# A change to a kernel

A Trainium2 kernel in raw Bass. Each change is traced through the code before it is run; then its result is given, and at the end why.

## The inputs

From the reference program:

~~~python
D_MODEL = 1024
BATCH = 1
SEQ = 256
DEPTH = 2
HEAD_DIM = 64
ROPE_THETA = 10000.0
Q_BLOCK = 128
MLA_HEADS = 4
MLA_NOPE = 64
MLA_ROPE = 32
MLA_V = 64
MLA_Q_LORA = 256
MLA_KV_LORA = 128
MOBA_HEADS = 6
MOBA_BLOCK = 256
MOBA_TOPK = 3
MOBA_Q_CHUNK = 32
DIL_HEADS = 6
DIL_PAIRS = ((128, 1), (512, 4), (2048, 16))
MLA_W = MLA_HEADS * MLA_V
MOBA_W = MOBA_HEADS * HEAD_DIM
DIL_W = DIL_HEADS * HEAD_DIM
MIX_W = MLA_W + MOBA_W + DIL_W
SPLITS = (MLA_Q_LORA, MLA_KV_LORA, MLA_ROPE, 3 * MOBA_W, 3 * DIL_W)
N_IN = sum(SPLITS)
N_EXPERTS = 64
N_GROUPS = 8
EXP_PER_GROUP = N_EXPERTS // N_GROUPS
TOP_K = 2
D_EXPERT = 256
MOE_BLOCK = 128
ALPHA = (2 * DEPTH) ** 0.25
BETA = (8 * DEPTH) ** -0.25
LN_EPS = 1e-5
RMS_EPS = 1e-6
kernel_name = "hymba_mla_moba_dilated_grouped_moe"
_drawn_inputs = setup_inputs
def setup_inputs(seed: int = 0) -> dict:
    key = jax.random.key(seed)
    ks = jax.random.split(key, 17)
    def nrm(k, shape, scale):
        return jax.random.normal(k, shape, jnp.float32) * scale
    x = nrm(ks[0], (BATCH, SEQ, D_MODEL), 1.0)
    col = jnp.concatenate([
        jnp.ones((MLA_Q_LORA + MLA_KV_LORA + MLA_ROPE + 2 * MOBA_W,), jnp.float32),
        jnp.full((MOBA_W,), BETA, jnp.float32),
        jnp.ones((2 * DIL_W,), jnp.float32),
        jnp.full((DIL_W,), BETA, jnp.float32)])
    w_in = nrm(ks[1], (DEPTH, D_MODEL, N_IN), D_MODEL ** -0.5) * col
    mla_q_norm = 1.0 + nrm(ks[2], (DEPTH, MLA_Q_LORA), 0.02)
    mla_w_uq = nrm(ks[3], (DEPTH, MLA_Q_LORA, MLA_HEADS * (MLA_NOPE + MLA_ROPE)), MLA_Q_LORA ** -0.5)
    mla_kv_norm = 1.0 + nrm(ks[4], (DEPTH, MLA_KV_LORA), 0.02)
    kv_col = jnp.tile(jnp.concatenate([jnp.ones((MLA_NOPE,), jnp.float32), jnp.full((MLA_V,), BETA, jnp.float32)]), MLA_HEADS)
    mla_w_ukv = nrm(ks[5], (DEPTH, MLA_KV_LORA, MLA_HEADS * (MLA_NOPE + MLA_V)), MLA_KV_LORA ** -0.5) * kv_col
    w_out = nrm(ks[6], (DEPTH, MIX_W, D_MODEL), MIX_W ** -0.5 * BETA)
    ln1_g = 1.0 + nrm(ks[7], (DEPTH, D_MODEL), 0.02)
    ln1_b = nrm(ks[8], (DEPTH, D_MODEL), 0.02)
    router_w = nrm(ks[9], (D_MODEL, N_EXPERTS), D_MODEL ** -0.5)
    router_b = nrm(ks[10], (N_EXPERTS,), 0.01)
    moe_w1 = nrm(ks[11], (DEPTH, N_EXPERTS, D_MODEL, D_EXPERT), D_MODEL ** -0.5)
    moe_w3 = nrm(ks[12], (DEPTH, N_EXPERTS, D_MODEL, D_EXPERT), D_MODEL ** -0.5)
    moe_w2 = nrm(ks[13], (DEPTH, N_EXPERTS, D_EXPERT, D_MODEL), D_EXPERT ** -0.5 * BETA)
    ln2_g = 1.0 + nrm(ks[14], (DEPTH, D_MODEL), 0.02)
    ln2_b = nrm(ks[15], (DEPTH, D_MODEL), 0.02)
    return {"x": x, "w_in": w_in, "mla_q_norm": mla_q_norm, "mla_w_uq": mla_w_uq,
            "mla_kv_norm": mla_kv_norm, "mla_w_ukv": mla_w_ukv, "w_out": w_out,
            "ln1_g": ln1_g, "ln1_b": ln1_b, "router_w": router_w, "router_b": router_b,
            "moe_w1": moe_w1, "moe_w3": moe_w3, "moe_w2": moe_w2,
            "ln2_g": ln2_g, "ln2_b": ln2_b}
def setup_inputs(seed=0):
    import zlib
    import numpy as np
    out = dict(_drawn_inputs(seed))
    spreads = {}
    factors = {'mla_q_norm': 8.0, 'mla_kv_norm': 8.0}
    for name, (base, spread) in spreads.items():
        noise = np.random.default_rng([zlib.crc32(name.encode()), seed]).standard_normal(out[name].shape)
        drawn = base * np.exp(spread * noise) if base else spread * noise
        out[name] = __import__('jax').numpy.asarray(drawn.astype(out[name].dtype))
    for name, factor in factors.items():
        out[name] = (out[name] * factor).astype(out[name].dtype)
    return out
~~~

## The kernel

This version passes the check below. Parts that the changes do not touch are left out, as marked.

~~~python
import numpy as np
DEPTH, SEQ, DM = 2, 256, 1024
P = 128
NT = SEQ // P
ROPE_THETA = 10000.0
MLA_HEADS, NOPE, ROPE, VDIM = 4, 64, 32, 64
Q_LORA, KV_LORA = 256, 128
HEADS, HD = 6, 64
GW = HEADS * HD
N_IN = Q_LORA + KV_LORA + ROPE + 6 * GW
QK = NOPE + ROPE
DC = DM // P
NE, NG, EPG, FE, TOP_K = 64, 8, 8, 256, 2
# ... lines 14 to 30 left out
def shape_constants():
# ... lines 32 to 38 left out
    for name, dim in (("64", HD), ("32", ROPE)):
        inv = np.float32(ROPE_THETA) ** (-np.arange(0, dim, 2, dtype=np.float32) / np.float32(dim))
        ang = np.arange(SEQ, dtype=np.float32)[:, None] * inv.astype(np.float32)[None, :]
        for fn, v in (("cos", np.cos(ang)), ("sin", np.sin(ang)), ("nsin", -np.sin(ang))):
            parts[fn + name] = v.reshape(NT, P, dim // 2).transpose(1, 0, 2).reshape(P, -1)
# ... lines 44 to 51 left out
    at, n = {}, 0
    for name, v in parts.items():
        at[name] = (n, v.shape[1])
        n += v.shape[1]
    return np.concatenate([np.asarray(v, np.float32) for v in parts.values()], 1), at
def program(nc, a, consts, const_at, out):
    import concourse.bass as bass
    from concourse import mybir
    from contextlib import ExitStack
    F, I32 = mybir.dt.float32, mybir.dt.int32
    ALU, ACT = mybir.AluOpType, mybir.ActivationFunctionType
    X = mybir.AxisListType.X
    w_in = a["w_in"].rearrange("l (h p c) n -> l p h c n", h=2, c=4)
    w_out = a["w_out"].rearrange("l (c p) n -> l p c n", p=P)
    w1 = a["moe_w1"].rearrange("l e (p c) f -> (l e) p (c f)", c=DC)
    w3 = a["moe_w3"].rearrange("l e (p c) f -> (l e) p (c f)", c=DC)
    w2 = a["moe_w2"].rearrange("l e (p c) d -> (l e) p (c d)", c=2)
    w1_pair = a["moe_w1"].rearrange("l (g z) (p c) f -> (l g) (z p) (c f)", z=2, c=2 * DC)
    w3_pair = a["moe_w3"].rearrange("l (g z) (p c) f -> (l g) (z p) (c f)", z=2, c=2 * DC)
    w2_pair = a["moe_w2"].rearrange("l (g z) (p c) d -> (l g) (z p) (c d)", z=2, c=4)
    x_in = a["x"].rearrange("b (t p) d -> p (b t) d", p=P)
    x_out = out.rearrange("b (t p) d -> p (b t) d", p=P)
    ctx = ExitStack()
    with ctx:
        def sb(name, cols, dt=F):
            return ctx.enter_context(nc.sbuf_tensor(name, [P, cols], dt))
        CT = sb("constants", consts.shape[1])
        x = sb("x", NT * DM)[:, :].rearrange("p (t d) -> p t d", t=NT)
        small = sb("small", 448)
        iters = sb("iters", 1, I32)
        w13_even = sb("w13_even", NB * W13)
        w2_even = sb("w2_even", NB * W2)
        w13_mem = sb("w13_odd", NB * W13)
        w2_mem = sb("w2_odd", NB * W2)
        moe_mem = sb("moe", 4096)
        def w13_views(mem):
            return [mem[:, k * W13:(k + 1) * W13].rearrange("p (m c f) -> p m c f", m=2, c=DC) for k in range(NB)]
        def w2_views(mem):
            return [mem[:, k * W2:(k + 1) * W2].rearrange("p (c d) -> p c d", c=2) for k in range(NB)]
        def pair_views(mem):
            return [mem[:, q * 2 * W2:(q + 1) * 2 * W2].rearrange("p (c d) -> p c d", c=4) for q in range(NB // 2)]
        def w13_pair_views(mem):
            return [mem[:, q * 2 * W13:(q + 1) * 2 * W13].rearrange("p (m c f) -> p m c f", m=2, c=2 * DC)
                    for q in range(NB // 2)]
        w2_pairs = [pair_views(w2_even), pair_views(w2_mem)]
        w13_pairs = [w13_pair_views(w13_even), w13_pair_views(w13_mem)]
        w13_slots = [w13_views(w13_even), w13_views(w13_mem)]
        w2_slots = [w2_views(w2_even), w2_views(w2_mem)]
        at = [None, 0]
        def within(mem):
            at[:] = [mem, 0]
        def part(n):
            v = at[0][:, at[1]:at[1] + n]
            at[1] += n
            assert at[1] <= at[0].shape[1], at
            return v
        def w_block(n):
# ... lines 109 to 170 left out
        ez, sg, sbias, v1, key = [part(NT * NE).rearrange("p (t e) -> p t e", t=NT) for i in range(5)]
        top8 = part(NT * NG * 8).rearrange("p (t g k) -> p t g k", t=NT, g=NG)
        g2, gw = [part(NT * NG).rearrange("p (t g) -> p t g", t=NT) for i in range(2)]
        ew = part(NT * NE).rearrange("p (t e) -> p t e", t=NT)
        find_one, find_mem = part(8), part(4 * 8)
        find_two = find_mem.rearrange("p (a b) -> p a b", a=4)[:, :, 0:2]
        assert at[1] <= DM
        def const(name, lo=0, hi=None):
            o, n = const_at[name]
            return CT[:, o + lo:o + (n if hi is None else hi)]
        ident = const("ident")
        PLAIN = MLA_HEADS * NOPE
        def turned(ap, t):
            return ap[:, t, PLAIN:].rearrange("p (h d) -> p h d", h=MLA_HEADS)
        ms, rstd = small[:, 0:8], small[:, 8:16]
        mean_var = small[:, 16:20].rearrange("p (t v) -> p t v", t=NT)
        stats = small[:, 20:56].rearrange("p (t i s) -> p t i s", t=NT, i=3)
        sumsq = small[:, 56:60]
        g_q, g_kv = small[:, 60:62], small[:, 62:63]
        red = small[:, 64:76]
        neg_max, row_sum, inv_sum = small[:, 80:112], small[:, 112:144], small[:, 144:176]
        kr = small[:, 176:240].rearrange("p (t d) -> p t d", t=NT)
        router_bias, logit_bias = small[:, 240:304], small[:, 304:368]
        g_cols = small[:, 368:384].rearrange("p (v c) -> p v c", v=2)
        r_cols = small[:, 384:400].rearrange("p (v c) -> p v c", v=2)
        n2_cols = small[:, 400:416].rearrange("p (v c) -> p v c", v=2)
        pair_cols = small[:, 416:448].rearrange("p (v c) -> p v c", v=2)
        shift = small[:, 76:78]
        bank = [ctx.enter_context(nc.psum_tensor(f"bank{i}", [P, 512], F)) for i in range(8)]
        q_bank, r_bank, t_bank = [[bank[i] for i in of] for of in ((2, 1, 0), (3, 0, 1), (0, 2, 0))]
        turn_bank = [bank[i] for i in (4, 5, 4, 5, 7, 7, 7, 7)]
        score_bank, pT_bank, o_bank = [bank[i] for i in (2, 3, 6, 7)], bank[4:6], bank[6]
        mix_bank = [bank[0:2], bank[2:4]]
        first_bank = [bank[2], bank[3], bank[1][:, 2 * P:], bank[0][:, 2 * P:]]
        Y = [[bank[4 + 2 * t + n] for n in range(2)] for t in range(NT)]
        class Signal:
            def __init__(self, name, per_layer=0, start=0):
                self.sem, self.per_layer = ctx.enter_context(nc.semaphore(name)), per_layer
                self.start = start
        ident_in, consts_in, router_in = Signal("ident_in"), Signal("consts_in"), Signal("router_in", 2 * 16)
        cols_in = Signal("norm_columns_in", 10 * 16)
        passed = Signal("passed")
        x_loaded = [Signal(f"x_loaded{t}") for t in range(NT)]
        stored = Signal("stored")
        quarter_in = [Signal(f"block_0_quarter_{q}_in", 16) for q in range(2)]
        block_in = [Signal(f"block_{b}_in", (32 if b else 16)) for b in range(7)]
        w_out_in = [Signal(f"w_out_half{h}_in", 16) for h in range(2)]
        mla_w_in = Signal("mla_weights_in", 8 * 16)
        ln_in = Signal("ln2_scales_in", 2 * 16)
        w13_in = [[Signal(f"w13_{parity}_in{k}") for k in range(NB)] for parity in ("even", "odd")]
        w2_in = [[Signal(f"w2_{parity}_in{k}") for k in range(NB)] for parity in ("even", "odd")]
        small_set, warm_set = Signal("small_set"), Signal("warm_set")
        x_ready = Signal("x_ready", 4)
        xT_psum, xT_dve, xT_act = Signal("xT_psum", 9), Signal("xT_dve", 3), Signal("xT_act", 8)
        h_psum, h_act = Signal("h_psum", 2), Signal("h_act", 2)
        x_sums, w_sums, prod, copied, comb = (
            Signal("x_sums", 4), Signal("w_sums", 12), Signal("qkv_products", 21), Signal("qkv_copies", 9),
            Signal("qkv_results", 11))
        roped_ok = Signal("roped_ok", 8)
        ropT_psum, ropT_sb = Signal("ropT_psum", 8), Signal("ropT_sb", 8)
        pow_in, pow_out = Signal("pow_in", 5), Signal("pow_out", 5)
        c_norm, cT_psum, cT_sb = Signal("c_norm", 1), Signal("cT_psum", 1), Signal("cT_sb", 1)
        up_psum, up_act, up_dve = Signal("up_psum", 4), Signal("up_act", 4), Signal("up_dve", 2)
        upT_psum, upT_sb = Signal("upT_psum", 2), Signal("upT_sb", 2)
        s_psum, s_masked, e_done = Signal("s_psum", 16), Signal("s_masked", 16), Signal("e_done", 16)
        p_done, pT_psum, pT_sb = Signal("p_done", 16), Signal("pT_psum", 16), Signal("pT_sb", 16)
        o_psum, o_sb = Signal("o_psum", PAIRS), Signal("o_sb", PAIRS)
        mix_psum = Signal("mix_psum", 5)
        sums_ok, sums_psum = Signal("router_sums", 1), Signal("router_sums_psum", 1)
# ... lines 240 to 246 stand in the diff
        gate_first = Signal("first_gate_matrix_used", 1)
        first_mid, first_late = Signal("first_batch_mid", 1), Signal("first_batch_late", 1)
        first_begin_sb, first_mid_sb = Signal("first_batch_begin_sb", 1), Signal("first_batch_mid_sb", 1)
        gathered = Signal("gathered_first_half"), Signal("gathered_second_half")
        part_psum, part_dve, part_act = Signal("part_psum", start=2 * NB), Signal("part_dve"), Signal("part_act")
        gu_psum, eg_ok, hn_ok = Signal("gu_psum"), Signal("eg_ok"), Signal("hn_ok")
        gated_ok, scT_psum, scT_sb = Signal("gated_ok"), Signal("scT_psum"), Signal("scT_sb")
        hT_psum, hT_sb = Signal("hT_psum"), Signal("hT_sb")
        y2_psum, y2_dve, y2_act, y_added = (
            Signal("y2_psum", start=2), Signal("y2_dve"), Signal("y2_act"), Signal("y_added", start=NT))
        pool_step = Signal("pool_step", POOL_STEPS)
        w2_last_in = [[Signal(f"w2_last_part{i}_row{c}_in", 16) for c in range(2)] for i in range(3)]
        shift_ok, n2_ready = Signal("n2_shift_ok", 2), Signal("n2_ready", 4)
        out_dve, out_act, out_psum = Signal("out_dve"), Signal("out_act"), Signal("out_psum")
        centered, stretch_ok = Signal("centered"), Signal("stretch_diagonal_ok")
        y2_part, y_third_sb = Signal("y2_last_parts_psum", 2), Signal("y_last_third_part_sb", 1)
        y_part, third_summed = Signal("y_last_parts_added", 4), Signal("y_last_third_part_summed", 2)
        w1_last_in, gate_part_psum = Signal("w1_last_in", 16), Signal("gate_part_psum", 1)
        gate_part_sb, gate_psum = Signal("gate_part_sb", 1), Signal("gate_psum", 1)
        dve_step, dve_batch_step = Signal("dve_step"), Signal("dve_batch_step")
        def after(eng, l, sig, n):
            eng.wait_ge(sig.sem, l * sig.per_layer + (n + sig.start))
        def plain(eng):
            eng.sem_inc(passed.sem, 1)
# ... lines 271 to 282 left out
        def _(sp):
# ... lines 284 to 286 left out
            for l in range(DEPTH):
# ... lines 288 to 377 left out
                after(sp, l, z_psum, 2)
# ... lines 379 to 434 left out
        def _(pool):
            nc.gpsimd.memset(small[:, 0:8], 1.0).then_inc(small_set.sem, 1)
# ... lines 437 to 439 left out
            for l in range(DEPTH):
# ... lines 441 to 456 left out
                def total(first, out):
                    plink(first)
                    a0 = fold_mem[0]
                    plink(pt(a0[:, 0:2, :], a0[:, 0:2, :], a0[:, 2:4, :], ALU.add))
                    return pt(out, a0[:, 0, :], a0[:, 1, :], ALU.add)
# ... lines 462 to 464 left out
                plink(total(pt(fold_mem[0], fold_mem[0], fold_mem[1], ALU.add), fold_mem[1][:, 0, :]))
# ... lines 466 to 468 left out
                total(pt(fold_mem[0], router[:, 0:4, :], router[:, 4:8, :], ALU.add), fold_mem[0][:, 0, :]).then_inc(sums_ok.sem, 1)
# ... lines 470 to 475 left out
        def _(pe):
# ... lines 477 to 492 left out
            for l in range(DEPTH):
# ... lines 494 to 781 left out
                def route(t, chunks, copied):
                    after(pe, l, xT_act, copied)
                    if t == 1 and chunks[0] == 0:
                        after(pe, l, z_lin, 1)
# ... lines 786 to 788 left out
                    if c == DC - 1:
                        last.then_inc(z_psum.sem, 1)
# ... lines 791 to 832 left out
                def gather_first(t):
                    for c in range(DC):
                        if c == 6:
                            after(pe, l, *((routed, 1) if t else (z_lin, 2)))
# ... lines 837 to 892 left out
                def up_gate(j, parity, k, seen):
                    b = b0 + (j + parity)
                    pe.wait_ge(w13_in[parity][k].sem, (b0 + j) * 8 + (seen - 16 * l * (parity and k == NB - 1)))
                    w = w13_slots[parity][k]
                    if k >= 2:
                        pe.wait_ge((part_dve if k % 2 == 0 else part_act).sem, b * 2 + 1)
                    for c in range(DC):
                        if k == 0 and c == 4:
                            pe.wait_ge(xg_act.sem, b + 1)
                        q = c % 4
                        last = mm(bank[k % 2][BLK * q:BLK * (q + 1), :], xg[:, c, BLK * k:BLK * (k + 1)],
                                  w[:, :, c, :], start=c < 4, stop=c >= 4)
                    last.then_inc(part_psum.sem, 1)
# ... lines 906 to 966 left out
                                          w2_pairs[parity][q][rows, c, 512 * h:512 * h + 512], start=c == 0, stop=c == 3)
                    last.then_inc(y2_psum.sem, 1)
                def down(parity, c, lo, hi, to):
                    for k in range(NB):
                        last = mm(to[BLK * k:BLK * (k + 1), 0:hi - lo], hT[:, c, BLK * k:BLK * (k + 1)],
                                  w2_slots[parity][k][:, c, lo:hi], start=c == 0, stop=c == 1)
                    return last
                def add_rows(t, lo, hi, start=False):
                    h = lo // 512
                    return mm(Y[t][h][:, lo - 512 * h:hi - 512 * h], scatter[:, t * P:(t + 1) * P], y_rows[:, lo:hi],
                              start=start, stop=True, skip_group_check=True)
                def all_down(j, parity):
                    pe.wait_ge(w2_in[parity][0].sem, (b0 + j) * 8 + (16 - 16 * l * parity))
                    pe.wait_ge(w2_in[parity][2].sem, (b0 + j) * 8 + (16 - 16 * l * parity))
                    for k in (1, 3):
                        pe.wait_ge(w2_in[parity][k].sem, 16 * (l + 1))
                    for h in range(2):
                        down(parity, 0, 512 * h, 512 * h + 512, bank[h])
                        last = down(parity, 1, 512 * h, 512 * h + 512, bank[h])
                    last.then_inc(y2_psum.sem, 1)
                def add_all(first=False):
                    for t in range(NT):
                        start = first and t == 1
                        add_rows(t, 0, 512, start)
                        add_rows(t, 512, 1024, start).then_inc(y_added.sem, 1)
# ... lines 992 to 1001 stand in the diff
                    pe.wait_ge(gated_ok.sem, b0 + 1)
                    turn_gated(bank[1])
                    gather(b0 + 1)
                    pe.wait_ge(scT_sb.sem, b0 + 1)
                    turn_hidden(b0)
                    all_down(0, 0)
                    pe.wait_ge(y2_dve.sem, b0 + 1)
                    pe.wait_ge(y2_act.sem, b0 + 1)
                    add_all(True)
                def batch(j, parity, seen=None, pairs=True, next_pairs=True, seeds=False):
                    b = b0 + (j + parity)
                    pe.wait_ge(xg_dve.sem, b + 1)
                    if seen is None:
                        for q in range(NB // 2):
                            up_gate_pair(j, parity, q)
                    else:
                        for k in range(NB):
                            up_gate(j, parity, k, seen)
                    pe.wait_ge(part_dve.sem, b * 2 + 2)
                    pe.wait_ge(part_act.sem, b * 2 + 2)
                    fold(bank[0], slice(0, 2 * FE)).then_inc(gu_psum.sem, 1)
                    pe.wait_ge(gated_ok.sem, b + 1)
                    turn_gated(bank[1])
                    (gather_pairs if next_pairs else gather)(b + 1)
# ... lines 1026 to 1039 left out
                def last_batch(j):
                    b = b0 + (j + 1)
                    pe.wait_ge(xg_dve.sem, b + 1)
                    for k in range(NB - 1):
                        up_gate(j, 1, k, 48 + 32 * l)
# ... lines 1045 to 1106 left out
        def _(v):
            base = v.alloc_register("dve_batches")
            v.reg_mov(base, 0)
            tt, ts, stt = nc.vector.tensor_tensor, nc.vector.tensor_scalar, nc.vector.scalar_tensor_tensor
# ... lines 1111 to 1113 left out
            def link(ins):
                steps[0] += 1
                ins.then_inc(dve_step.sem, 1)
                v.wait_ge(dve_step.sem, steps[0])
            for l in range(DEPTH):
# ... lines 1119 to 1121 left out
                def copy_xT(t):
# ... lines 1123 to 1128 left out
                    for h, cols in ((0, (0, 1)), (1, (0, 1))) if t == 0 else ((0, (0, 1, 2, 3)),):
                        after(v, l, xT_psum, 2 * t + h + 1)
                        for c in cols:
                            last = ts(xT[:, 4 * h + c, t * P:(t + 1) * P], bank[2 * h if t == 0 else 2][:, c * P:(c + 1) * P],
                                      n2_cols[:, 0, 4 * h + c:4 * h + c + 1], n2_cols[:, 1, 4 * h + c:4 * h + c + 1],
                                      ALU.mult, ALU.add)
                        last.then_inc(xT_dve.sem, 1)
                def finish_rows(t):
                    after(v, l, xT_psum, 2 * t + 2)
                    after(v, l - 1, ln_in, 32)
                    for v_, op in ((0, ALU.mult), (1, ALU.add)):
# ... lines 1140 to 1144 left out
                        if v_ == 0:
                            link(last)
                def rope(dst, src, tmp, cos, sin, nsin):
                    tt(tmp[:, :, 0, :], src[:, :, 1, :], nsin, ALU.mult)
                    link(tt(tmp[:, :, 1, :], src[:, :, 0, :], sin, ALU.mult))
                    link(tt(dst, src, cos, ALU.mult))
                    return tt(dst, dst, tmp, ALU.add)
# ... lines 1152 to 1158 left out
                def combine(n, p, need, copies, to, one, other):
                    after(v, l, prod, 7 * p + need)
                    after(v, l, copied, 3 * p + copies)
                    signal(tt(to, one, other[:, 0:GW], ALU.add), comb, 4 * p + n)
# ... lines 1163 to 1195 left out
                def squares(t):
                    after(v, l, h_act, t + 1)
                    for i, (o, n) in enumerate(((0, Q_LORA), (Q_LORA, KV_LORA))):
                        link(nc.vector.tensor_tensor_reduce(
                            out=rot[:, 0:n], in0=c0[:, t, o:o + n], in1=c0[:, t, o:o + n], scale=1.0, scalar=0.0,
                            op0=ALU.mult, op1=ALU.add, accum_out=sumsq[:, 2 * i + t:2 * i + t + 1]))
                after(v, l, xT_dve, 3)
                after(v, l, xT_act, 3)
                signal(tt(s1, quarter_rows(1, lower), quarter_rows(1, upper), ALU.add), x_sums, 1)
# ... lines 1205 to 1211 left out
                ts(ms[:, 0:2], sumsq[:, 0:2], 1.0 / Q_LORA, RMS_EPS, ALU.mult, ALU.add)
                ts(ms[:, 2:4], sumsq[:, 2:4], 1.0 / KV_LORA, RMS_EPS, ALU.mult, ALU.add).then_inc(pow_in.sem, 1)
# ... lines 1214 to 1216 left out
                for t in range(NT):
                    for i, (o, n) in enumerate(((0, Q_LORA), (Q_LORA, KV_LORA))):
                        last = ts(c0[:, t, o:o + n], c0[:, t, o:o + n], rstd[:, 2 * i + t:2 * i + t + 1], None, ALU.mult)
# ... lines 1220 to 1223 left out
                for t in range(NT):
                    link(rope(halves(kr[:, t, :], 1, ROPE // 2), halves(c0[:, t, Q_LORA + KV_LORA:C0], 1, ROPE // 2),
# ... lines 1226 to 1239 left out
                def mask(n):
                    scale = (QK if n < MLA_HEADS else HD) ** -0.5
# ... lines 1242 to 1245 left out
                    for t, (lo, hi) in enumerate(((0, P), (P, SK))):
                        last = nc.vector.tensor_tensor_reduce(
                            out=probs[n % PROBS][:, lo:hi], in0=score_bank[n if n < MLA_HEADS else n % 2][:, lo:hi],
                            in1=const(mask, P if t == 0 else 0, SEQ),
                            scale=-scale, scalar=3e38, op0=ALU.add, op1=ALU.min,
                            accum_out=neg_max[:, 2 * n + t:2 * n + t + 1])
                    last.then_inc(s_masked.sem, 1)
                def scale_probs(n):
                    after(v, l, e_done, n + 1)
                    link(nc.vector.reciprocal(inv_sum[:, 2 * n:2 * n + 2], row_sum[:, 2 * n:2 * n + 2]))
                    for t, (lo, hi) in enumerate(((0, P), (P, SK))):
                        last = ts(probs[n % PROBS][:, lo:hi], probs[n % PROBS][:, lo:hi],
# ... lines 1258 to 1310 left out
                if l:
                    finish_rows(0)
                after(v, l, sums_psum, 1)
                stt(out=router, in0=bank[7][:, 0:NE].unsqueeze(1).broadcast_to([P, DC, NE]), scalar=-1.0 / DM, in1=router,
                    op0=ALU.mult, op1=ALU.add).then_inc(router_ok.sem, 1)
                nc.vector.tensor_copy(logit_bias, bank[7][:, NE:2 * NE]).then_inc(logit_bias_ok.sem, 1)
                def add_part(t, i, cols, source):
                    after(v, l, mix_psum, 2 * t + i + 1)
                    after(v, l, x_ready, 2 * t + 2)
                    signal(stt(out=zb[t][:, cols], in0=x[:, t, cols], scalar=float(ALPHA), in1=source,
                               op0=ALU.mult, op1=ALU.add), z_ready, 2 * t + i + 1)
                    return nc.vector.bn_stats(stats[:, t, i, :], zb[t][:, cols])
                def add_mix(t, h):
                    return add_part(t, h, slice(h * 512, (h + 1) * 512), mix_bank[t][h][:, :])
                def add_quarter(q):
                    return add_part(1, q - 1, slice(q * 256, (q + 1) * 256), (bank[3], bank[6])[q - 2][:, 0:256])
                def moments(t, o, eps, parts=2):
                    link(nc.vector.bn_aggr(mean_var[:, t, :], stats[:, t, 0:parts, :].rearrange("p i s -> p (i s)")))
                    ts(ms[:, o:o + 1], mean_var[:, t, 1:2], eps, None, ALU.add).then_inc(pow_in.sem, 1)
                def scores(t):
                    after(v, l, pow_out, 2 + t)
                    link(ts(shift[:, t:t + 1], mean_var[:, t, 0:1], rstd[:, 4 + t:5 + t], -1.0, ALU.mult, ALU.mult))
                    after(v, l, z_psum, t + 1)
                    after(v, l, logit_bias_ok, 1)
                    signal(stt(out=ez[:, t, :], in0=bank[0][:, t * NE:(t + 1) * NE], scalar=rstd[:, 4 + t:5 + t],
# ... lines 1336 to 1344 stand in the diff
                    link(last)
                def select(t):
                    link(tt(g2[:, t, :], top8[:, t, :, 0], top8[:, t, :, 1], ALU.add))
                    link(nc.vector.tensor_reduce(find_one[:, 0:1], g2[:, t, :], X, ALU.max))
                    link(nc.vector.match_replace(gw[:, t, :], find_one, g2[:, t, :], BIG))
                    link(stt(out=v1[:, t, :].rearrange("p (g e) -> p g e", g=NG),
                             in0=gw[:, t, :].unsqueeze(2).broadcast_to([P, NG, EPG]), scalar=-NEG,
                             in1=sbias[:, t, :].rearrange("p (g e) -> p g e", g=NG), op0=ALU.subtract, op1=ALU.min))
                    link(nc.vector.max(find_mem[:, 0:8], v1[:, t, :]))
                    link(nc.vector.match_replace(ew[:, t, :], find_two, v1[:, t, :], BIG))
                    signal(ts(key[:, t, :], ew[:, t, :], BIG, None, ALU.is_equal), picked, t + 1)
                def weigh_scores(t):
                    link(tt(gate[:, t, :], sg[:, t, :], key[:, t, :], ALU.mult))
                def sum_inverse(t):
                    link(nc.vector.tensor_reduce(red[:, 2 + t:3 + t], gate[:, t, :], X, ALU.add))
                    link(nc.vector.reciprocal(red[:, 4 + t:5 + t], red[:, 2 + t:3 + t]))
                def scale_gates(t):
                    link(ts(gate[:, t, :], gate[:, t, :], red[:, 4 + t:5 + t], 1.0 / ALPHA, ALU.mult, ALU.mult))
                def choose_tile(e, t):
                    here = pos[:, t, bass.ds(e * NB, NB)].unsqueeze(2).broadcast_to([P, NB, BLK])
                    return tt(chosen[:, t, :].rearrange("p (k s) -> p k s", k=NB),
                              const("slot").unsqueeze(1).broadcast_to([P, NB, BLK]), here, ALU.is_equal)
                def place(t):
                    after(v, l, rank_psum, t + 1)
                    link(stt(out=pos[:, t, :], in0=bank[1][:, t * NE:(t + 1) * NE], scalar=1.0, in1=key[:, t, :],
                             op0=ALU.add, op1=ALU.mult))
# ... lines 1371 to 1376 left out
                def weigh(e, b):
# ... lines 1378 to 1382 left out
                    ts(here, here, -float(BLK), None, ALU.add).then_inc(gated_ok.sem, 1)
                    v.wait_ge(gated_ok.sem, b + 1)
                def copy_gathered(g, pairs=False):
                    v.wait_ge(gathered[0].sem, g + 1)
                    if pairs:
                        for c in range(DC):
                            last = ts(xg_pair[:, c, :], bank[2][:, 64 * c:64 * c + 64], pair_cols[:, 0, c:c + 1],
                                      pair_cols[:, 1, c:c + 1], ALU.mult, ALU.add)
                        last.then_inc(xg_dve.sem, 1)
                        return
                    for c in range(4):
                        last = ts(xg[:, c, :], bank[2][:, c * P:(c + 1) * P], g_cols[:, 0, c:c + 1], g_cols[:, 1, c:c + 1],
                                  ALU.mult, ALU.add)
                    last.then_inc(xg_dve.sem, 1)
                for h in range(2):
                    link(add_mix(0, h))
                moments(0, 4, LN_EPS)
                link(nc.vector.memset(find_one, BIG))
                link(nc.vector.memset(find_mem, BIG))
# ... lines 1402 to 1406 left out
                link(add_mix(1, 0))
                signal(place(0), chosen_first, 1)
                link(add_quarter(2))
                link(add_quarter(3))
# ... lines 1411 to 1420 left out
                link(nc.vector.tensor_reduce(red[:, 0:1], bank[0][:, 2 * NE:3 * NE], X, ALU.max))
                link(ts(v1[:, 0, 0:MAX_ROUNDS - 1], const("thresholds"), red[:, 0:1], None, ALU.is_lt))
                link(nc.vector.tensor_reduce(red[:, 1:2], v1[:, 0, 0:MAX_ROUNDS - 1], X, ALU.add))
                signal(ts(iters[:, :], red[:, 1:2], float(BATCHES), float(BATCHES - 2), ALU.mult, ALU.add), routed, 1)
                after(v, l, cols_in, 160)
                def scale_first(c):
                    return ts(xg[:, c, :], first_bank[c // 2][:, c % 2 * P:(c % 2 + 1) * P], g_cols[:, 0, c:c + 1],
                              g_cols[:, 1, c:c + 1], ALU.mult, ALU.add)
# ... lines 1429 to 1435 left out
                def batch(j, last_of_all, e_next, first=False, pairs=False, w13_pairs=False, next_pairs=False,
# ... lines 1437 to 1454 left out
                    stt(out=eg, in0=eg, scalar=1.0, in1=gate_in, op0=ALU.add, op1=ALU.mult).then_inc(dve_batch_step.sem, 1)
# ... lines 1456 to 1475 left out
                    if seeds:
                        after(v, l, seed_psum, 2)
                        for c in range(4):
                            last = ts(seed_mem[1][:, c, :], bank[2][:, c * P:(c + 1) * P], g_cols[:, 0, c:c + 1],
                                      g_cols[:, 1, c:c + 1], ALU.mult, ALU.add)
# ... lines 1481 to 1490 left out
                def deviation(t):
                    after(v, l, pow_out, 4 + t)
                    ts(shift[:, t:t + 1], mean_var[:, t, 0:1], rstd[:, 6 + t:7 + t], -1.0, ALU.mult, ALU.mult
# ... lines 1494 to 1505 left out
                link(part_sums(0, 2))
                moments(0, 6, LN_EPS / ALPHA ** 2, 3)
                v.wait_ge(y_added.sem, b1 * NT + 2)
                link(part_sums(1, 2))
                if l < DEPTH - 1:
                    deviation(0)
                moments(1, 7, LN_EPS / ALPHA ** 2, 3)
                if l < DEPTH - 1:
                    deviation(1)
                else:
                    after(v, l, ln_in, 32)
                    for t in range(NT):
                        for h in range(2):
                            cols = slice(h * 512, (h + 1) * 512)
                            stt(out=x[:, t, cols], in0=Y[t][h][:, :], scalar=mean_var[:, t, 0:1], in1=ln2_gb[:, 0, cols],
                                op0=ALU.subtract, op1=ALU.mult).then_inc(centered.sem, 1)
                    v.wait_ge(centered.sem, 4)
                    after(v, l, pow_out, 5)
                    stt(out=x[:, 1, 512:], in0=x[:, 1, 512:], scalar=rstd[:, 7:8], in1=ln2_gb[:, 1, 512:],
                        op0=ALU.mult, op1=ALU.add).then_inc(out_dve.sem, 1)
        @block.scalar
        def _(act):
            base = act.alloc_register("act_batches")
            act.reg_mov(base, 0)
            fn = nc.scalar.activation
            act.dma_start(CT[:, 0:P], consts[:, 0:P]).then_inc(ident_in.sem, 16)
            act.wait_ge(small_set.sem, 1)
            def copy(dst, src):
                return fn(dst, src, ACT.Copy)
            copy(small[:, 8:16], small[:, 0:8])
            for l in range(DEPTH):
                def copy_xT(t, g, n):
                    after(act, l, xT_psum, n)
                    copy(xT[:, 4 * g:4 * g + 4, t * P:(t + 1) * P],
                         bank[2 * t + g][:, :].rearrange("p (c t) -> p c t", c=4)).then_inc(xT_act.sem, 1)
                def take_x(t):
                    if l == 0:
                        after(act, l, xT_psum, 2 * t + 2)
                        copy(xT[:, 4:8, t * P:(t + 1) * P], bank[2 * t + 1][:, :].rearrange("p (c t) -> p c t", c=4)
                             ).then_inc(xT_act.sem, 2 - t)
                        return
                    for h, cols in ((0, (2, 3)), (1, (2, 3))) if t == 0 else ((1, (0, 1, 2, 3)),):
                        after(act, l, xT_psum, 2 * t + h + 1)
                        for c in cols:
                            last = fn(xT[:, 4 * h + c, t * P:(t + 1) * P],
                                      bank[2 * h + 1 if t == 0 else 3][:, c * P:(c + 1) * P], ACT.Identity,
                                      scale=n2_cols[:, 0, 4 * h + c:4 * h + c + 1],
                                      bias=n2_cols[:, 1, 4 * h + c:4 * h + c + 1])
                        last.then_inc(xT_act.sem, 1)
                def normalise(l, t, halves=(0, 1)):
                    after(act, l, shift_ok, t + 1)
                    for h in halves:
                        fn(x[:, t, h * 512:(h + 1) * 512], Y[t][h][:, :], ACT.Identity,
                           scale=rstd[:, 6 + t:7 + t], bias=shift[:, t:t + 1]).then_inc(n2_ready.sem, 1)
                def take_roped(i, dst, t):
                    after(act, l, ropT_psum, i + 1)
                    copy(dst[:, :, t * P:(t + 1) * P],
                         turn_bank[i][:, 0:GW].rearrange("p (i t) -> p i t", i=3)).then_inc(ropT_sb.sem, 1)
                def copy_bank(p, n):
                    after(act, l, prod, 7 * p + 2 * n - 1)
                    if n == 1:
                        after(act, l, w_sums, 4 * p + 1)
                    copy(w_blk[2 * p + 1][:, n - 1, :], q_bank[p][:, 0:GW]).then_inc(copied.sem, 1)
                def exps(n):
                    after(act, l, s_masked, n + 1)
                    for t, (lo, hi) in enumerate(((0, P), (P, SK))):
                        c = 2 * n + t
                        last = fn(probs[n % PROBS][:, lo:hi], probs[n % PROBS][:, lo:hi], ACT.Exp,
                                  bias=neg_max[:, c:c + 1], scale=-1.0, accum_out=row_sum[:, c:c + 1])
                    last.then_inc(e_done.sem, 1)
                def take_turned(i):
                    for z in range(2):
                        after(act, l, pT_psum, 2 * i + z + 1)
                        if i and z == 0:
                            after(act, l, o_psum, i)
                        copy(probsT[z], pT_bank[z][:, 0:SK]).then_inc(pT_sb.sem, 1)
                def take_output(i):
                    after(act, l, o_psum, i + 1)
                    copy(oT[:, i, :], o_bank[:, 0:SEQ]).then_inc(o_sb.sem, 1)
                take_x(0)
                if l:
                    normalise(l - 1, 1)
                take_x(1)
# ... lines 1589 to 1594 stand in the diff
                after(act, l, cT_psum, 1)
                for c in range(2):
                    fn(cqT[:, c, :], bank[4][:, c * SEQ:(c + 1) * SEQ], ACT.Identity, scale=g_q[:, c:c + 1])
                fn(ckvT, bank[5][:, 0:SEQ], ACT.Identity, scale=g_kv).then_inc(cT_sb.sem, 1)
                copy_bank(0, 3)
                take_roped(0, qT[0], 0)
                after(act, l, up_psum, 1)
                copy(qaT[:, 0:2, :], bank[6][:, :].rearrange("p (i t) -> p i t", i=2)).then_inc(up_act.sem, 1)
                after(act, l, up_psum, 2)
                copy(qan[:, :, PLAIN:], bank[7][:, 0:2 * P].rearrange("p (t n) -> p t n", t=NT)).then_inc(up_act.sem, 1)
                take_roped(1, kT[0], 1)
                after(act, l, up_psum, 3)
                copy(kaT[:, 0:2, :], bank[6][:, :].rearrange("p (i t) -> p i t", i=2)).then_inc(up_act.sem, 1)
                after(act, l, up_psum, 4)
                copy(va.rearrange("p t h d -> p t (h d)"), bank[7][:, :].rearrange("p (t n) -> p t n", t=NT)
                     ).then_inc(up_act.sem, 1)
                copy_bank(1, 1)
                for i, dst in enumerate((qaT, kaT)):
                    take_roped(2 + i, (qT, kT)[i][0], 1 - i)
                    if i == 1:
                        copy_bank(1, 2)
                    after(act, l, upT_psum, i + 1)
                    copy(dst[:, 2, :], bank[6 + i][:, 0:SEQ]).then_inc(upT_sb.sem, 1)
                copy_bank(1, 3)
                exps(0)
                exps(1)
                exps(2)
                exps(3)
                copy_bank(2, 1)
                for i in range(3):
                    if i:
                        copy_bank(2, i + 1)
                    take_turned(i)
                    take_roped(4 + i, (qT, kT)[i // 2][1], (1, 0, 0)[i])
                    exps(4 + 2 * i)
                    take_output(i)
                    exps(5 + 2 * i)
                take_turned(3)
                take_roped(7, kT[1], 1)
                take_output(3)
                for i in range(4, 8):
                    take_turned(i)
                    if i == 4:
                        exps(10)
                        exps(11)
                    take_output(i)
# ... lines 1641 to 1649 stand in the diff
                    after(act, l, n_ready, 2)
                    after(act, l, seed_psum, t + 1)
                    for c in chunks:
                        last = fn(seed_mem[t][:, c, :], of[c // 4][:, c % 4 * P:(c % 4 + 1) * P], ACT.Identity,
                                  scale=g_cols[:, 0, c:c + 1], bias=g_cols[:, 1, c:c + 1])
                    last.then_inc(seed_act.sem, 1)
                copy_xT(0, 0, 5)
                copy_xT(0, 1, 6)
                route(0)
                copy_xT(1, 0, 7)
                for q in (2, 3):
                    after(act, l, xT_psum, 6 + q)
                    copy(xT[:, 2 * q:2 * q + 2, P:2 * P],
                         (bank[3], bank[7])[q - 2][:, 0:256].rearrange("p (c t) -> p c t", c=2)).then_inc(xT_act.sem, 1)
                route(1)
                after(act, l, cols_in, 160)
                scale_seeds(0, range(DC), Y[0])
                b0 = batches_before(act, base)
                def copy_gathered(g, pairs=False):
                    act.wait_ge(gathered[1].sem, g + 1)
                    if pairs:
                        for c in range(DC):
                            last = fn(xg_pair[:, DC + c, :], bank[3][:, 64 * c:64 * c + 64], ACT.Identity,
                                      scale=pair_cols[:, 0, DC + c:DC + c + 1], bias=pair_cols[:, 1, DC + c:DC + c + 1])
                        last.then_inc(xg_act.sem, 1)
                        return
                    for c in range(4, DC):
                        last = fn(xg[:, c, :], bank[3][:, (c - 4) * P:(c - 3) * P], ACT.Identity,
                                  scale=g_cols[:, 0, c:c + 1], bias=g_cols[:, 1, c:c + 1])
                    last.then_inc(xg_act.sem, 1)
                def scale_first(c):
                    return fn(xg[:, c, :], first_bank[c // 2][:, c % 2 * P:(c % 2 + 1) * P], ACT.Identity,
                              scale=g_cols[:, 0, c:c + 1], bias=g_cols[:, 1, c:c + 1])
# ... lines 1683 to 1689 left out
                def copy_partial(b, k, source=bank[1]):
                    act.wait_ge(part_psum.sem, b * NB + (part_psum.start + k + 1))
                    copy(partial[:, k, :], source[:, :]).then_inc(part_act.sem, 1)
                def squash():
                    return fn(eg, bank[0][:, 0:FE], ACT.Tanh, scale=0.5).then_inc(eg_ok.sem, 1)
                def copy_scatter(b, source):
                    act.wait_ge(scT_psum.sem, b + 1)
                    copy(scatter, source[:, 0:SEQ]).then_inc(scT_sb.sem, 1)
                def batch(j, w13_pairs=False, next_pairs=False, seeds=False):
# ... lines 1699 to 1706 left out
                    copy(y_rows[:, 512:1024], bank[1][:, :]).then_inc(y2_act.sem, 1)
                    if seeds:
                        scale_seeds(1, range(4, DC), bank[2:4])
                def last_batch(j):
# ... lines 1711 to 1714 left out
                    copy(partial[:, NB - 1, 0:FE], bank[1][:, 0:FE]).then_inc(gate_part_sb.sem, 1)
# ... lines 1716 to 1718 left out
                    copy(partial[:, NB - 1, FE:2 * FE], bank[2][:, 0:FE]).then_inc(part_act.sem, 1)
                    (lo, hi), (end, _) = LAST_COLS[1:]
                    after(act, l, y2_part, 2)
                    copy(y_rows[:, lo:hi], bank[3][:, 0:hi - lo]).then_inc(y_third_sb.sem, 1)
                    act.wait_ge(y2_psum.sem, b + (y2_psum.start + 1))
                    copy(y_rows[:, end:], bank[0][:, 0:DM - end]).then_inc(y2_act.sem, 1)
# ... lines 1725 to 1734 left out
            for t in range(NT):
                after(act, DEPTH - 1, pow_out, 4 + t)
                fn(stretch_diag[t], ident, ACT.Identity, scale=rstd[:, 6 + t:7 + t]).then_inc(stretch_ok.sem, 1)
            for n, (t, h, i) in enumerate(by_tensor):
                act.wait_ge(out_psum.sem, n + 1)
                copy(x[:, t, h * 512:(h + 1) * 512], bank[i][:, :]).then_inc(out_act.sem, 1)
# ... lines 1741 to 1755 left out
~~~

## The check

Each version is built for the chip and then run in the instruction-level simulator with its race detector on. The run must end, and the outputs must be finite and agree with the reference within bounds. A version can fail by a data race, a semaphore race, a deadlock, NaN or inf, wrong values, a read of memory that it has not written, or a refusal by the build. The simulator fills memory that was never written with NaN and refuses most reads of bytes that still belong to an earlier tile.

## Change 1, to the kernel above

~~~diff
--- before.py
+++ after.py
@@ -240,7 +240,7 @@
         router_ok, logit_bias_ok = Signal("router_ok", 1), Signal("logit_bias_ok", 1)
         z_ready, n_ready = Signal("z_ready", 5), Signal("n_ready", 2)
         seed_psum, seed_act, seed_dve = Signal("seed_psum", 2), Signal("seed_act", 2), Signal("seed_dve", 1)
-        z_psum, z_lin, z_exp = Signal("z_psum", 2), Signal("z_lin", 2), Signal("z_exp", 2)
+        z_psum, z_lin, z_squashed = Signal("z_psum", 2), Signal("z_lin", 2), Signal("z_squashed", 2)
         picked, rank_psum, routed = Signal("picked", 2), Signal("rank_psum", 3), Signal("routed", 1)
         chosen_first = Signal("first_tile_chosen", 1)
         chosen_ok, xg_dve, xg_act = Signal("chosen_ok"), Signal("xg_dve"), Signal("xg_act")
@@ -992,10 +992,10 @@
                 def first_batch():
                     first_up_gate()
                     up_gate(0, 0, 1, 32 + 32 * l)
+                    up_gate(0, 0, 2, 32 + 32 * l)
+                    up_gate(0, 0, 3, 32 + 32 * l)
                     after(pe, l, seed_act, 1)
                     seed_rows(0)
-                    up_gate(0, 0, 2, 32 + 32 * l)
-                    up_gate(0, 0, 3, 32 + 32 * l)
                     pe.wait_ge(part_dve.sem, b0 * 2 + 2)
                     pe.wait_ge(part_act.sem, b0 * 2 + 2)
                     fold(bank[0], slice(0, 2 * FE)).then_inc(gu_psum.sem, 1)
@@ -1336,9 +1336,7 @@
                                in1=logit_bias, op0=ALU.mult, op1=ALU.add), z_lin, t + 1)
                     if t == 1:
                         scale_gates(0)
-                    after(v, l, z_exp, t + 1)
-                    link(ts(ez[:, t, :], ez[:, t, :], 1.0, None, ALU.add))
-                    link(nc.vector.reciprocal(sg[:, t, :], ez[:, t, :]))
+                    after(v, l, z_squashed, t + 1)
                     link(tt(sbias[:, t, :], sg[:, t, :], router_bias, ALU.add))
                     for g in range(NG):
                         last = nc.vector.max(top8[:, t, g, :], sbias[:, t, g * EPG:(g + 1) * EPG])
@@ -1589,6 +1587,8 @@
                 for t in range(NT):
                     after(act, l, h_psum, t + 1)
                     copy(c0[:, t, :], bank[t][:, 0:C0]).then_inc(h_act.sem, 1)
+                if l:
+                    fn(small[:, 8:16], small[:, 0:8], ACT.Exp)
                 copy_bank(0, 1)
                 copy_bank(0, 2)
                 after(act, l, mla_w_in, 128)
@@ -1641,9 +1641,10 @@
                     if i < 6:
                         exps(2 * i + 4)
                         exps(2 * i + 5)
+                fn(small[:, 8:16], small[:, 0:8], ACT.Sigmoid)
                 def route(t):
                     after(act, l, z_lin, t + 1)
-                    fn(ez[:, t, :], ez[:, t, :], ACT.Exp, scale=-1.0).then_inc(z_exp.sem, 1)
+                    fn(sg[:, t, :], ez[:, t, :], ACT.Sigmoid).then_inc(z_squashed.sem, 1)
                     fn(x[:, t, :].rearrange("p (c d) -> p d c", c=DC), zb[t].rearrange("p (d c) -> p d c", c=DC),
                        ACT.Identity, scale=rstd[:, 4 + t:5 + t], bias=shift[:, t:t + 1]).then_inc(n_ready.sem, 1)
                 def scale_seeds(t, chunks, of):
~~~

### Trace

1. The hunks in order.
   - `z_exp` becomes `z_squashed`, still 2 per layer.
   - PE `first_batch`: `up_gate` k=2 and k=3 move ahead of the `seed_act` wait and `seed_rows(0)`. This touches banks 0 and 1, `part_psum`, `part_dve`, `part_act` and the Y[0] banks.
   - DVE `scores`: the add-one and the reciprocal into `sg` are removed, and the wait becomes `z_squashed`.
   - ACT, layer 1 only: an Exp from `small[:, 0:8]` into `small[:, 8:16]` after the two `h_act` copies.
   - ACT, both layers: a Sigmoid over the same columns before `route`. Inside `route`, a Sigmoid goes from `ez` to `sg`.

2. Semaphore counts of the rename. `route(0)` and `route(1)` each increment `z_squashed` once, so layer 0 reaches 1 and 2, and layer 1 reaches 3 and 4. DVE waits `l * 2 + t + 1`, giving 1, 2, 3, 4. The printed lines keep no use of `z_exp`. The counts agree.

3. Arithmetic of the router score. Before, `ez` became exp(-z), then 1 + exp(-z), then its reciprocal in `sg`. That is sigmoid(z), which ACT now writes directly. DVE later reads `sg` in `sbias` and in `weigh_scores`, both behind the `z_squashed` wait. `ez` is no longer rewritten, and `sg` is a separate `part` of 128 columns, written on `[P, 64]` per tile. Shapes and memories are legal for ACT. Whether `sg` aliases an older buffer rests on lines left out. ACT's write follows `z_lin`, which a DVE instruction signals after all its earlier linked work.

4. Does the PE move close a cycle? Take layer 0, b0 = 0. `up_gate(0, 0, 2, ...)` waits `part_dve` >= 1 and k=3 waits `part_act` >= 1. Those are copies of the k=0 and k=1 partials. ACT runs `scale_seeds(0, range(DC), Y[0])` before its first-batch code, and that needs `seed_psum` 1 from work which PE issues before `first_batch`. No printed ACT wait ahead of the partial copies needs `seed_rows(0)`. `seed_rows(0)` still follows its `seed_act` wait and precedes `add_all(True)`, which uses start only for t=1. The bank 0 and 1 reuse waits travel inside `up_gate`. No cycle is visible.

5. What are `small[:, 8:16]` and `small[:, 0:8]`? The kernel says `ms, rstd = small[:, 0:8], small[:, 8:16]`. They are live buffers, not scratch. The original start-up `copy(small[:, 8:16], small[:, 0:8])` runs after `small_set`, before any statistics exist. The two new instructions run in mid-layer.

6. The Sigmoid before `route`: who else touches these columns then? On ACT the last steps are `take_output(7)`, incrementing `o_sb`, then the Sigmoid with no wait and no increment. On DVE, `add_mix(0, h)` waits `mix_psum`, then `moments(0, 4, LN_EPS)` does `ts(ms[:, 4:5], mean_var[:, 0, 1:2], ...)` with `pow_in`. Is DVE's write of `ms[:, 4]` ordered after ACT's read of it? At most, the chain from ACT is `o_sb` of `take_output(7)`, PE mix, `mix_psum`, DVE. It starts at the instruction before the Sigmoid, so it says nothing about the Sigmoid's completion. ACT's next printed increments are `xT_act` copies and `z_squashed`; the xT copies await `n_ready` or `xT_psum` data, which lie downstream of this statistic. In the other direction, ACT waits for nothing from DVE before the Sigmoid. Read and write of column 4 are unordered.

7. The output side. `rstd[:, 4]` is produced between `pow_in` and `pow_out`; its writer's line is left out. `scores(0)` reads `rstd[:, 4:5]` after `pow_out` 2. The Sigmoid writes the same column with nothing ordering it before that read. If it ran late it would replace the inverse deviation by a sigmoid of the variance. ACT's strict FIFO orders only ACT's own stream, so it does not close this.

   One correction to step 6: the `xT_act` increments come after the Sigmoid in the text, as `copy_xT(0, 0, 5)` stands below it. They wait `xT_psum` 5, made from `zb[0]` or later work. `moments(0, ...)` has no printed wait on `xT_act`, so the finding stands.

8. The layer-1 Exp. It follows `h_act` 2. DVE waits `h_act` 2 in `squares(1)`, then writes `ms[:, 0:2]` and `ms[:, 2:4]`. The increment again belongs to the copy before the Exp. A later `copied` wait might sit in the lines left out between, so this pair is probable, not proven. The Sigmoid pair in layer 0 is met earlier anyway.

9. Are the values finite? Layer 0 `ms` holds 1.0 or small variances, and Sigmoid is bounded. In time order the Sigmoid likely ends before the mix matmuls, so numbers would often be right. A detector working from ordering still sees the conflict.

10. Weighing: the rename, the formula and the PE reorder hold. The mid-layer Sigmoid reads `ms` and writes `rstd` with no semaphore against DVE's `ms` write and `rstd` read in layer 0. The forecast is a data race on `small`.

Verdict before the run: it fails with a data race (chance of passing: 10 in 100).

### Result

The version failed with a data race.

~~~text
RaceCondition: Single-core race (core 0)
WRITE(small) without proper synchronization with prior op READ(small) which is Activation instruction #89, but this WRITE is only synchronized with Activation instructions through #88.
Prior Instruction I-6566 : ACT Activation out=[dt.float32@small_set+8:[[448, 128], [1, 8]]] in=[dt.float32@small_set:[[448, 128], [1, 8]], 0, 1, 0] func=ActivationFunctionType.Sigmoid 
Current Instruction I-5107 : DVE TensorScalarPtr wait:S[dve_step]>=49 out=[dt.float32@small_set+4:[[448, 128], [1, 1]]] in=[dt.float32@small_set+17:[[448, 128], [1, 1]], 0.00001] op0=AluOpType.add reverse0=False op1=AluOpType.bypass reverse1=False apply_transpose=False is_tensor_scalar_addr=False is_scalar_tensor_tensor=False is_tensor_tensor_scan=False negate_second_output=False  update:S[pow_in]++1
~~~

## Trying a fix

Steps 5 and 6 found this. I-6566, the new Sigmoid (Activation #89), reads `small` columns 0 to 7; I-5107 writes `ms[:, 4:5]` knowing Activation only through #88. The repair gives both table-warming calls a constant input and an unshared output.

~~~diff
--- before.py
+++ after.py
@@ -1532,4 +1532,5 @@
                 return fn(dst, src, ACT.Copy)
             copy(small[:, 8:16], small[:, 0:8])
+            act.wait_ge(ident_in.sem, 16)
             for l in range(DEPTH):
                 def copy_xT(t, g, n):
@@ -1589,5 +1590,5 @@
                     copy(c0[:, t, :], bank[t][:, 0:C0]).then_inc(h_act.sem, 1)
                 if l:
-                    fn(small[:, 8:16], small[:, 0:8], ACT.Exp)
+                    fn(small[:, 78:80], ident[:, 0:2], ACT.Exp)
                 copy_bank(0, 1)
                 copy_bank(0, 2)
@@ -1642,5 +1643,5 @@
                         exps(2 * i + 4)
                         exps(2 * i + 5)
-                fn(small[:, 8:16], small[:, 0:8], ACT.Sigmoid)
+                fn(small[:, 78:80], ident[:, 0:2], ACT.Sigmoid)
                 def route(t):
                     after(act, l, z_lin, t + 1)
~~~

Both calls now read `ident`, loaded once and covered by the new wait for its 16 increments, and write columns 78 and 79, between `shift` and `neg_max`, which no printed view covers. So `ms` and `rstd` stay untouched mid-layer. The risks are a left-out use of those two columns, and a fault hidden so far in the moved `up_gate` calls, whose partial copies might overwrite something `seed_rows(0)` reads. Neither shows in print, so a pass is likely. Chance of passing: 83 in 100.

The patched version failed with a data race.

~~~text
RaceCondition: Single-core race (core 0)
WRITE(moe) without proper synchronization with prior op READ(moe) which is PE instruction #445, but this WRITE is only synchronized with PE instructions through #436.
Prior Instruction I-1387 :  PE Matmult wait:S[seed_act]>=1 out=[dt.float32@bank4_set:[[512, 128], [8, 64]]] in=[dt.float32@constants_set:[[1259, 64], [1, 64]], dt.float32@moe_set+1024:[[4096, 64], [1, 128]]] start_tensor_calc=True stop_tensor_calc=True is_transpose=True tile_size=(64, 128) tile_position=(0, 0) 
Current Instruction I-5280 : DVE TensorCopy wait:S[part_psum]>=R[DVE_tmp_5277] out=[dt.float32@moe_set+1024:[[4096, 128], [1, 512]]] in=[dt.float32@bank0_set:[[512, 128], [1, 512]]]  update:S[part_dve]++1
~~~

### A second try, on top of the first

The run shows that the race on `small` is gone and that a second fault, which it hid, now shows in `moe`. Prior I-1387 is PE #445, the first transposing matmul of `seed_rows(0)`: it waits `seed_act` and reads `moe` from column 1024. Current I-5280 is DVE's copy of `bank0` into 512 columns from 1024, which is `partial[:, 2, :]`, since one partial fills 512. It waits only for the third `part_psum` increment of the first batch, likely PE #436, the end of `up_gate` k=2. So `seed_mem[0]` shares those bytes. The change put `up_gate` k=2 before `seed_rows(0)`, so that increment no longer covers the seed reads. The reads must precede it. DVE's first-batch calls are left out, so the order on PE is the place to mend, for k=3 as well.

~~~diff
--- before.py
+++ after.py
@@ -993,8 +993,8 @@
                     first_up_gate()
                     up_gate(0, 0, 1, 32 + 32 * l)
+                    after(pe, l, seed_act, 1)
+                    seed_rows(0)
                     up_gate(0, 0, 2, 32 + 32 * l)
                     up_gate(0, 0, 3, 32 + 32 * l)
-                    after(pe, l, seed_act, 1)
-                    seed_rows(0)
                     pe.wait_ge(part_dve.sem, b0 * 2 + 2)
                     pe.wait_ge(part_act.sem, b0 * 2 + 2)
~~~

PE now issues the `seed_rows(0)` reads before the matmuls whose `part_psum` increments release the copies of partials 2 and 3, as in the passing kernel. No count or wait value changes. The Sigmoid written straight into `sg` and the two relocated warming calls stay. The remaining risks are layer 1's Exp, a left-out use of columns 78 and 79, and the values of the Sigmoid route. The run stopped before any output comparison, but the algebra agrees. Chance of passing: 91 in 100.

The patched version passed the check.

The run confirms both repairs in the simulator's check; the patched version was not run on a chip. They cure the faults by separating the warming calls' operands from `ms` and `rstd` and by putting the seed reads before the increments. The new `ident_in` wait may be more order than needed. The PE hunk of change 1 is taken back whole; the Sigmoid and the warming calls stay. That partial 3 also overlaps `seed_mem[0]` was a guess, and moving k=3 alone was not run.

## Why change 1 failed

The rule, from both messages, is that a write must be ordered after an earlier read of the same bytes, and an increment on an instruction before that read does not order it. Before the change, no printed mid-layer activation touched `ms` or `rstd` just to load a table: the start-up `copy(small[:, 8:16], small[:, 0:8])` ran before any statistics existed.

The same rule decides the second race. Before the change `seed_rows(0)` stood ahead of `up_gate` k=2, so the `part_psum` increment that releases the copy came after the seed reads. Moved behind k=3, those reads followed the increment by the eight matmuls of k=3.

On a chip, engines synchronise only through semaphores, as the Trainium skill's architecture page states. The reported read alone feeds a throwaway result, but that result lands in `rstd`. A late Sigmoid could overwrite `rstd[:, 4:5]` before `scores(0)` uses it. That harm is possible, not run, and the usual timing may hide it.

The trace in hindsight. The forecast of a race on `small` was right, and step 6 decided it. One sentence of step 6 is false as written: ACT does wait for DVE before the Sigmoid, since `exps` waits `s_masked`, which DVE increments in `mask`. Those waits all precede the DVE write of `ms[:, 4:5]`, so the finding stands. The same step's claim that the data of the xT copies lies downstream of this statistic has no printed support: those copies wait only for `xT_psum`, and `scores` applies `rstd` afterwards. The finding needs that no DVE wait up to `moments(0, ...)` covers, directly or through another engine, an ACT increment at or after the Sigmoid.

Step 10's statement that the PE reorder holds is refuted by the second race. Step 4 looked for a cycle, the banks and the start flags, and did not ask which bytes of `moe` the partial copies overwrite after `up_gate` k=2.

Step 7's claim that `xT_psum` 5 comes from `zb[0]` or later and step 3's aliasing of `sg` rest on left-out lines. The patched version keeps the Sigmoid into `sg` and passes, which supports the rename and the formula. The layer-1 Exp of step 8 was not reported in any run; its access to `ms` and `rstd` is removed, and so is the write to `rstd` of step 7.

To carry over. When a dummy activation is added to preload a table, check whose columns it reads and writes at that point in the program: operands that were free at start-up may be live statistics in mid-layer, and an increment on the preceding instruction does not cover it. When a read is moved behind an increment, check which writes that increment releases and whether they share its bytes.
